# A change to a kernel

A Trainium2 kernel in Tile. Each change is traced through the code before it is run; then its result is given, and at the end why.

## The inputs

From the reference program:

~~~python
D_MODEL = 2048
BATCH = 1
SEQ = 512
DEPTH = 1
MIX_WIDTH = D_MODEL
ATTN_WIDTH = MIX_WIDTH // 2
LRU_WIDTH = MIX_WIDTH - ATTN_WIDTH
HEAD_DIM = 64
N_Q_HEADS = ATTN_WIDTH // HEAD_DIM
N_KV_HEADS = 4
Q_PER_KV = N_Q_HEADS // N_KV_HEADS
WINDOW = 128
BLOCK = 128
ROPE_THETA = 10000.0
LRU_BLOCK = 64
N_LRU_BLOCKS = LRU_WIDTH // LRU_BLOCK
CONV_WIDTH = 4
CONV_PAD_LEFT = 2
CONV_PAD_RIGHT = CONV_WIDTH - 1 - CONV_PAD_LEFT
LRU_C = 8.0
PEER_HEADS = 8
PEER_QDIM = 256
PEER_HALF = PEER_QDIM // 2
N_KEYS = 128
N_EXPERTS = N_KEYS * N_KEYS
PEER_TOPK = 16
PEER_CHUNK = 128
EPS = 1e-6
NEG = -1e30
Q_COLS = N_Q_HEADS * HEAD_DIM
KV_COLS = N_KV_HEADS * HEAD_DIM
IN_COLS = Q_COLS + 2 * KV_COLS + 2 * LRU_WIDTH
kernel_name = "hymba_swa_rglru_peer_encoder"
~~~

The reference program's inputs, by name, type and shape:

~~~text
x: float32 [1, 512, 2048]
g_mix: float32 [1, 2048]
w_in: float32 [1, 2048, 3584]
sink: float32 [1, 16]
conv_w: float32 [1, 4, 1024]
conv_b: float32 [1, 1024]
fwd_wa: float32 [1, 16, 64, 64]
fwd_ba: float32 [1, 1024]
fwd_wx: float32 [1, 16, 64, 64]
fwd_bx: float32 [1, 1024]
fwd_lam: float32 [1, 1024]
bwd_wa: float32 [1, 16, 64, 64]
bwd_ba: float32 [1, 1024]
bwd_wx: float32 [1, 16, 64, 64]
bwd_bx: float32 [1, 1024]
bwd_lam: float32 [1, 1024]
g_attn_out: float32 [1, 1024]
g_lru_out: float32 [1, 1024]
w_out: float32 [1, 2048, 2048]
g_ffn: float32 [1, 2048]
w_pq: float32 [1, 2048, 2048]
sub_k1: float32 [1, 8, 128, 128]
sub_k2: float32 [1, 8, 128, 128]
u_emb: float32 [1, 16384, 2048]
v_emb: float32 [1, 16384, 2048]
g_final: float32 [2048]
~~~

## The kernel

This version passes the check below. Parts that the changes do not touch are left out, as marked.

~~~python
from contextlib import ExitStack
import numpy as np
import concourse.bass as bass
import concourse.tile as tile
from concourse import mybir
from concourse._compat import with_exitstack
F32 = mybir.dt.float32
F32R = mybir.dt.float32r
I32 = mybir.dt.int32
U32 = mybir.dt.uint32
AF = mybir.ActivationFunctionType
ALU = mybir.AluOpType
AX = mybir.AxisListType
PSUM = bass.MemoryType.PSUM
DRAM = bass.MemoryType.DRAM
S = 512
D = 2048
KD = D // 128
NT = S // 128
EPS = 1e-6
NEG = -1e30
NQ = 16
NKV = 4
HD = 64
NH = 8
TOPK = 16
NSLOT = NH * TOPK
NBLK = 128
GRP = 4
NG = NBLK // GRP
DT = 3
DW = DT * 128
TB = 32
NTB = DW // TB
C_GMIX = 0
C_CW = 16
C_CB = 48
C_BA = 56
C_BX = 72
C_LAM = 88
C_GA = 104
C_GB = 112
NCOL = 120
# ... lines 44 to 67 left out
):
    nc = tc.nc
    V, A, P, T = nc.vector, nc.scalar, nc.gpsimd, nc.tensor
    def pool(name, bufs=1, side="left", **kw):
        es = ExitStack()
        p = es.enter_context(tc.tile_pool(name=name, bufs=bufs, side=side, reuse_waits="tile", **kw))
        ctx.callback(es.close)
        return p, es.close
    ctx.enter_context(tc.manual_schedule())
    const, _ = pool("const")
    rawp, _ = pool("raw", bufs=2)
    hip, _ = pool("hi", bufs=2)
    lop, _ = pool("lo", bufs=2)
    stat, _ = pool("stat", bufs=2)
    psA = ctx.enter_context(tc.tile_pool(name="psA", bufs=4, space=PSUM))
    psB = ctx.enter_context(tc.tile_pool(name="psB", bufs=2, space=PSUM))
    psC = ctx.enter_context(tc.tile_pool(name="psC", bufs=2, space=PSUM))
    dram = ctx.enter_context(tc.tile_pool(name="dram", bufs=1, space=DRAM))
    gd = dram.tile([128, NTB, NBLK, TB], F32, name="gd")
    id_sb = const.tile([128, 128], F32, name="id_sb")
    io_sb = const.tile([128, 128], F32, name="io_sb")
    eps_sb = const.tile([128, 1], F32, name="eps_sb")
    cols_sb = const.tile([128, NCOL], F32, name="cols_sb")
    def col(c):
        return cols_sb[:, c:c + 1]
    srcs = []
    w1_order = [0, 2]
    for ct in range(2, 8):
# ... lines 96 to 99 left out
    for c in (2, 0, 1):
        for kq in range(4):
            srcs.append((w2[c, kq], "p k c -> p (k c)"))
    for half in (1, 0):
        for c in range(4):
            for kq in range(2):
                srcs.append((w_out[c, 2 * half + kq], "p k c -> p (k c)"))
    for c in range(4):
        for kq in range(4):
            srcs.append((w_pq[c, kq], "p k c -> p (k c)"))
    vv = v_emb.rearrange("(g j e) (c n) -> g c e j n", j=GRP, e=128, n=512)
    def usrc(g):
        return [(u_t[g * GRP + j], None) for j in range(GRP)]
    def vsrc(g):
        return [(vv[g, c], "v") for c in range(4)]
    srcs += usrc(0) + usrc(1)
    for g in range(NG):
        srcs += vsrc(g)
        if g + 2 < NG:
            srcs += usrc(g + 2)
    N1 = 16
    st = {"next": 0, "split": 0, "n3": N1, "xp": None}
    parts = {}
    def split(i):
        src, how = srcs[i]
        raw = rawp.tile([128, D], F32, tag="raw", name="raw")
        if how == "v":
            nc.sync.dma_start(out=raw.rearrange("p (j n) -> p j n", j=GRP), in_=src)
        elif how is None:
            nc.sync.dma_start(out=raw, in_=src)
        else:
            nc.sync.dma_start(out=raw, in_=src.rearrange(how))
        extra = i < st["n3"] and i % 3 == 2
        hi = (st["xp"] if extra else hip).tile([128, D], F32R, tag="hi", name="hi")
        lo = (st["xp"] if extra else lop).tile([128, D], F32R, tag="lo", name="lo")
        A.copy(hi, raw)
        V.tensor_tensor(lo, raw, hi.bitcast(F32), op=ALU.subtract)
        parts[i] = (hi, lo)
    def ahead(n):
        while st["split"] < min(st["next"] + n, len(srcs)):
            split(st["split"])
            st["split"] += 1
    def take(n=2):
        ahead(3 if st["next"] + 2 < st["n3"] else n)
        i = st["next"]
        st["next"] += 1
        return parts.pop(i)
    def mm3(ps, ah, al, bh, bl, first, last):
        T.matmul(ps, ah, bh, start=first, stop=False)
        T.matmul(ps, ah, bl, start=False, stop=False)
        T.matmul(ps, al, bh, start=False, stop=last)
    def rstd_of(ssq, n, w=1):
        r = stat.tile([128, w], F32, tag=f"rstd{w}", name="rstd")
        A.activation(out=r, in_=ssq, func=AF.Sqrt, scale=1.0 / n, bias=eps_sb)
        V.reciprocal(out=r, in_=r)
        return r
    xgp, xg_close = pool("xg")
    ytl, ytl_close = pool("ytl", side="right")
# ... lines 158 to 160 left out
    xh = xgp.tile([128, KD, S], F32R, name="xh")
    xl = xgp.tile([128, KD, S], F32R, name="xl")
    ylh = ytl.tile([128, 8, S], F32R, name="ylh")
    yll = ytl.tile([128, 8, S], F32R, name="yll")
    rstd = const.tile([128, NT], F32, name="rstd")
    rstd8 = const.tile([128, NT], F32, name="rstd8")
    rstdb = const.tile([128, NT], F32, name="rstdb")
    rstda = const.tile([128, NT], F32, name="rstda")
    nc.sync.dma_start(out=cols_sb, in_=cols)
    V.memset(eps_sb, EPS)
    for u in range(4):
        raw = xsp.tile([128, D], F32, tag="xs", name="xs")
        nc.sync.dma_start(out=raw, in_=xt[u].rearrange("p k t -> p (k t)"))
        for kk in range(4):
# ... lines 175 to 184 left out
    P.dma_start(out=id_sb, in_=ident)
    P.dma_start(out=io_sb, in_=iota)
    ssq = stat.tile([128, NT], F32, name="ssq")
    for tt in range(NT):
        raw = xsp.tile([128, D], F32, tag="xs", name="xs")
        nc.sync.dma_start(out=raw, in_=x[tt * 128:(tt + 1) * 128, :])
        A.activation(out=raw, in_=raw, func=AF.Square, accum_out=ssq[:, tt:tt + 1])
    r4 = rstd_of(ssq, D, NT)
    V.tensor_copy(rstd, r4)
    V.tensor_scalar(out=rstd8, in0=r4, scalar1=HD ** -0.5, scalar2=None, op0=ALU.mult)
# ... lines 195 to 197 left out
    rbc = lru1.tile([128, S], F32, name="rbc")
    ones = lru1.tile([128, 128], F32, name="ones")
    sp2 = lru1.tile([128, 16], F32, name="sp2")
    sp4 = lru1.tile([128, 16], F32, name="sp4")
    hb = lru1.tile([128, 32], F32, name="hb")
    gwt = [lru1.tile([128, 4, 128], F32, name=f"gwt{i}") for i in range(2)]
    xrp = lru1.tile([128, S + 3], F32, name="xrp")
# ... lines 205 to 208 left out
    def load_gw(ct):
        t = gwt[ct % 2]
        P.dma_start(out=t[0:64, :, 0:64], in_=gw[ct, 0:64])
        P.dma_start(out=t[64:128, :, 64:128], in_=gw[ct, 64:128])
    load_gw(0)
    load_gw(1)
    V.tensor_scalar(out=hb, in0=cols_sb[:, C_BA:C_BA + 32], scalar1=0.5, scalar2=None, op0=ALU.mult)
    lam = cols_sb[:, C_LAM:C_LAM + 16]
    nl = lru2.tile([128, 16], F32, name="nl")
    sg = lru2.tile([128, 16], F32, name="sg")
    t1 = lru2.tile([128, 16], F32, name="t1")
    t2 = lru2.tile([128, 16], F32, name="t2")
    V.tensor_scalar(out=nl, in0=lam, scalar1=-1.0, scalar2=None, op0=ALU.mult)
    V.tensor_tensor(sg, lam, nl, op=ALU.min)
    A.activation(out=sg, in_=sg, func=AF.Sigmoid)
    V.tensor_scalar(out=t1, in0=sg, scalar1=-1.0, scalar2=2.0, op0=ALU.mult, op1=ALU.add)
    V.reciprocal(out=t1, in_=t1)
    V.tensor_tensor(t1, t1, sg, op=ALU.mult)
    V.tensor_tensor(t2, t1, t1, op=ALU.mult)
    V.tensor_scalar(out=sp2, in0=t2, scalar1=1.0 / 17, scalar2=None, op0=ALU.mult)
    for n in (15, 13, 11, 9, 7, 5, 3):
        V.scalar_tensor_tensor(out=sp2, in0=sp2, scalar=1.0 / n, in1=t2, op0=ALU.add, op1=ALU.mult)
    V.scalar_tensor_tensor(out=sp2, in0=sp2, scalar=1.0, in1=t1, op0=ALU.add, op1=ALU.mult)
    V.tensor_scalar(out=nl, in0=nl, scalar1=0.0, scalar2=None, op0=ALU.max)
    V.scalar_tensor_tensor(out=sp2, in0=sp2, scalar=2.0, in1=nl, op0=ALU.mult, op1=ALU.add)
    V.tensor_scalar(out=sp2, in0=sp2, scalar1=2.0, scalar2=None, op0=ALU.mult)
    V.tensor_scalar(out=sp4, in0=sp2, scalar1=-2.0, scalar2=None, op0=ALU.mult)
    def proj_cm(pp=psB, tag="B"):
        hi, lo = take()
        ps = pp.tile([128, S], F32, tag=tag, name="ps_cm")
        for k in range(KD):
            c = slice(k * 128, (k + 1) * 128)
            mm3(ps, hi[:, c], lo[:, c], xh[:, k, :], xl[:, k, :], k == 0, k == KD - 1)
        return ps
    ps_y = psC.tile([128, NT], F32, tag="C", name="ps_y")
    cvs, gls, gpss, seqs, hs, pend = {}, {}, {}, {}, {}, []
    def lru_conv(ct, ps):
        V.tensor_tensor(xrp[:, 2:2 + S], ps, rbc, op=ALU.mult)
        cv = lru2.tile([128, S], F32, tag="cv", name="cv", bufs=2)
        V.tensor_scalar(out=cv, in0=xrp[:, 0:S], scalar1=col(C_CW + ct), scalar2=col(C_CB + ct),
                        op0=ALU.mult, op1=ALU.add)
        for j in range(1, 4):
            V.scalar_tensor_tensor(out=cv, in0=xrp[:, j:j + S], scalar=col(C_CW + 8 * j + ct),
                                   in1=cv, op0=ALU.mult, op1=ALU.add)
        cvs[ct] = cv
    def lru_gates(ct):
        gps = []
        for g in range(4):
            p = psA.tile([128, S], F32, tag="A", name=f"ps_gate{g}")
            T.matmul(p, gwt[ct % 2][:, g, :], cvs[ct], start=True, stop=True)
            gps.append(p)
        gpss[ct] = gps
        if ct + 2 < 8:
            load_gw(ct + 2)
    def lru_act(ct):
        gps = gpss.pop(ct)
        q = []
        for d in range(2):
            c = 8 * d + ct
            e = lru2.tile([128, S], F32, tag=f"e{d}", name=f"e{d}")
            ti = lru2.tile([128, S], F32, tag=f"i{d}", name=f"i{d}")
            A.activation(out=e, in_=gps[2 * d], func=AF.Tanh, scale=0.5, bias=hb[:, c:c + 1])
            A.activation(out=ti, in_=gps[2 * d + 1], func=AF.Tanh, scale=0.5, bias=hb[:, 16 + c:17 + c])
            q.append([e, ti])
        for d in range(2):
            c = 8 * d + ct
            s = lru2.tile([128, S], F32, tag=f"s{d}", name=f"s{d}")
            A.activation(out=s, in_=q[d][0], func=AF.Tanh, scale=sp2[:, c:c + 1], bias=sp2[:, c:c + 1])
            q[d].append(s)
        for d in range(2):
            c = 8 * d + ct
            e = q[d][0]
            A.activation(out=e, in_=e, func=AF.Exp, scale=sp4[:, c:c + 1], bias=sp4[:, c:c + 1])
        for d in range(2):
            w = lru2.tile([128, S], F32, tag=f"w{d}", name=f"w{d}")
            A.activation(out=w, in_=q[d][2], func=AF.Sqrt)
            q[d].append(w)
        seqs[ct] = q
    def lru_scan(ct):
        q = seqs.pop(ct)
        cv = cvs.pop(ct)
        for e, ti, s, w in q:
            V.scalar_tensor_tensor(out=s, in0=e, scalar=1.0, in1=s, op0=ALU.add, op1=ALU.mult)
        for e, ti, s, w in q:
            V.scalar_tensor_tensor(out=w, in0=e, scalar=1.0, in1=w, op0=ALU.add, op1=ALU.mult)
        for e, ti, s, w in q:
            V.scalar_tensor_tensor(out=ti, in0=ti, scalar=1.0, in1=cv, op0=ALU.add, op1=ALU.mult)
        for e, ti, s, w in q:
            V.tensor_scalar(out=s, in0=s, scalar1=-1.0, scalar2=1.0, op0=ALU.mult, op1=ALU.add)
        for e, ti, s, w in q:
            V.scalar_tensor_tensor(out=w, in0=w, scalar=0.5, in1=ti, op0=ALU.mult, op1=ALU.mult)
        for d, (e, ti, s, w) in enumerate(q):
            sl = (slice(None), slice(None, None, -1)) if d else (slice(None), slice(None))
            V.tensor_tensor_scan(out=e[sl], data0=s[sl], data1=w[sl], initial=0.0, op0=ALU.mult, op1=ALU.add)
        h = lru2.tile([128, S], F32, tag="h", name="h", bufs=2)
        V.tensor_tensor(h, q[0][0], q[1][0], op=ALU.add)
        hs[ct] = h
    def lru_gelu(ct):
        A.activation(out=gls[ct], in_=gls[ct], func=AF.Gelu_apprx_tanh)
    def lru_out(ct):
        y, gl = hs.pop(ct), gls.pop(ct)
        V.tensor_tensor(y, y, gl, op=ALU.mult)
        ysq = lru2.tile([128, S], F32, tag="ysq", name="ysq")
        P.tensor_tensor(ysq, y, y, op=ALU.mult)
        A.activation(out=ylh[:, ct, :], in_=y, func=AF.Copy, scale=col(C_GB + ct))
        V.scalar_tensor_tensor(out=yll[:, ct, :], in0=y, scalar=col(C_GB + ct),
                               in1=ylh[:, ct, :].bitcast(F32), op0=ALU.mult, op1=ALU.subtract)
        pend.append((ct, ysq))
    def y_ssq(ct, ysq):
        for tt in range(NT):
            T.matmul(ps_y[:, tt:tt + 1], ysq[:, tt * 128:(tt + 1) * 128], ones[:, 0:1],
                     start=(ct == 0 and tt == 0), stop=(ct == 7 and tt == NT - 1))
    def gate_in(ct, ps):
        gl = lru2.tile([128, S], F32, tag="gl", name="gl", bufs=2)
        V.tensor_tensor(gl, ps, rbc, op=ALU.mult)
        gls[ct] = gl
    def flush_ssq():
        while pend:
            y_ssq(*pend.pop(0))
    ps_0 = proj_cm(psA, "A")
    ps_1 = proj_cm(psA, "A")
    ps_g = proj_cm()
    ps_rb = psC.tile([128, S], F32, tag="C", name="ps_rb")
    for tt in range(NT):
        rb = lru2.tile([128, 128], F32, tag="rb", name="rb", bufs=2)
        V.tensor_scalar(out=rb, in0=ones, scalar1=rstd[:, tt:tt + 1], scalar2=None, op0=ALU.mult)
        T.matmul(ps_rb[:, tt * 128:(tt + 1) * 128], rb, id_sb, start=True, stop=True)
    V.tensor_copy(rbc, ps_rb)
    lru_conv(0, ps_0)
    lru_gates(0)
    lru_act(0)
    lru_conv(1, ps_1)
    gate_in(0, ps_g)
    lru_scan(0)
    for ct in range(2, 9):
        if ct < 8:
            ps_r = proj_cm()
        else:
            ps_g = proj_cm()
        flush_ssq()
        lru_gates(ct - 1)
        lru_gelu(ct - 2)
        lru_act(ct - 1)
        if ct < 8:
# ... lines 353 to 358 left out
    def piece(c_units, lh, ll, outer=None):
        ps = [psA.tile([128, 512], F32, tag="A", name=f"ps_p{tt}") for tt in range(NT)]
        nk = 4 * c_units
        for kq in range(c_units):
            hi, lo = take()
            todo = [(kk, tt) for kk in range(4) for tt in range(NT)]
            if kq == 0 and outer:
                todo = [(kk, tt) for tt in outer for kk in range(4)]
            for kk, tt in todo:
                k = 4 * kq + kk
                c = slice(kk * 512, (kk + 1) * 512)
                mm3(ps[tt], lh(k, tt), ll(k, tt), hi[:, c], lo[:, c], k == 0, k == nk - 1)
            yield kq, ps
    def xsl(t):
        return lambda k, tt: t[:, k, tt * 128:(tt + 1) * 128]
    gen = piece(4, xsl(xh), xsl(xl))
    next(gen)
    lru_out(7)
    next(gen)
    flush_ssq()
    next(gen)
    ssqb = stat.tile([128, NT], F32, name="ssqb")
    V.tensor_copy(ssqb, ps_y)
    rb4 = rstd_of(ssqb, 1024, NT)
    V.tensor_copy(rstdb, rb4)
    lru2_close()
    lru1_close()
# ... lines 386 to 388 left out
    qT = qkp.tile([128, 8, S], F32, name="qT")
    kT = qkp.tile([128, NKV, S], F32, name="kT")
    vt = qkp.tile([128, NT, NKV * HD], F32, name="vt")
    rope_sb = qkp.tile([128, 2, NT, 32], F32, name="rope_sb")
    mask_sb = qkp.tile([128, 384], F32, name="mask_sb")
    sink_sb = qkp.tile([128, NQ], F32, name="sink_sb")
    P.dma_start(out=rope_sb, in_=rope)
    P.dma_start(out=mask_sb, in_=mask)
    P.dma_start(out=sink_sb, in_=sink.to_broadcast([128, NQ]))
    def do_rope(src, nh, tt, dst):
        def bc(i):
            return rope_sb[:, i, tt, :].unsqueeze(1).to_broadcast([128, nh, 32])
        s4 = src.rearrange("p (h two d) -> p h two d", two=2, d=32)
        x1, x2 = s4[:, :, 0, :], s4[:, :, 1, :]
        a = rop.tile([128, nh, 32], F32, tag="ra", name="ra")
        b = rop.tile([128, nh, 32], F32, tag="rb", name="rb")
        V.tensor_tensor(a, x1, bc(0), op=ALU.mult)
        P.tensor_tensor(b, x2, bc(1), op=ALU.mult)
        V.tensor_tensor(dst[:, :, 0:32], a, b, op=ALU.subtract)
        a2 = rop.tile([128, nh, 32], F32, tag="ra", name="ra2")
        b2 = rop.tile([128, nh, 32], F32, tag="rb", name="rb2_")
        V.tensor_tensor(a2, x2, bc(0), op=ALU.mult)
        P.tensor_tensor(b2, x1, bc(1), op=ALU.mult)
        V.tensor_tensor(dst[:, :, 32:64], a2, b2, op=ALU.add)
    def transposes(src, n, dst):
        pt = psC.tile([128, 512], F32, tag="C", name="pt")
        for j in range(n):
            T.transpose(pt[:, j * 128:(j + 1) * 128], src[:, j * 128:(j + 1) * 128], id_sb)
        A.copy(dst, pt[:, 0:n * 128].rearrange("p (j t) -> p j t", j=n))
    def k_evac(tt, ps):
        s = rop.tile([128, 512], F32, tag="st", name="st_k", bufs=4)
        A.activation(out=s[:, 0:256], in_=ps[:, 0:256], func=AF.Copy, scale=rstd[:, tt:tt + 1])
        A.activation(out=vt[:, tt, :], in_=ps[:, 256:512], func=AF.Copy, scale=rstd[:, tt:tt + 1])
        def rest():
            o = rop.tile([128, NKV, 2, HD], F32, tag="ro", name="ro_k")
            do_rope(s[:, 0:256], NKV, tt, o[:, :, 0, :])
            P.tensor_copy(o[:, :, 1, :], o[:, :, 0, :])
            return lambda: transposes(o.rearrange("p a b c -> p (a b c)"), 4, kT[:, :, tt * 128:(tt + 1) * 128])
        return rest
    def q_evac(c, tt, ps):
        s = rop.tile([128, 512], F32, tag="st", name="st_q", bufs=4)
        A.activation(out=s, in_=ps, func=AF.Copy, scale=rstd8[:, tt:tt + 1])
        def rest():
            o = rop.tile([128, 8, HD], F32, tag="ro", name="ro_q")
            do_rope(s, 8, tt, o)
            return lambda: transposes(o.rearrange("p a b -> p (a b)"), 4,
                                      qT[:, 4 * c:4 * c + 4, tt * 128:(tt + 1) * 128])
        return rest
    _, ps = next(gen)
    todo = [k_evac(tt, ps[tt]) for tt in range(NT)]
    for c in (0, 1):
        gen = piece(4, xsl(xh), xsl(xl))
        late = []
        for kq, ps in gen:
            for f in late:
                f()
            late = []
            if todo:
                late.append(todo.pop(0)())
        for f in late:
            f()
# ... lines 450 to 453 left out
    xg_close()
    x2p, _ = pool("x2")
    yta, yta_close = pool("yta")
    att, att_close = pool("att", bufs=2, side="right")
    att1, att1_close = pool("att1", bufs=1, side="right")
    x2 = x2p.tile([128, NT, D], F32, name="x2")
    yah = yta.tile([128, 8, S], F32R, name="yah")
    yal = yta.tile([128, 8, S], F32R, name="yal")
    P.dma_start(out=x2, in_=x.rearrange("(t p) d -> p t d", p=128))
    y_cur = {}
    ssqa = stat.tile([128, NT], F32, name="ssqa")
    def att_scores(n, pr):
        k0, k1 = max(n - 1, 0), min(n + 1, NT - 1)
        nk = (k1 - k0 + 1) * 128
        s = att.tile([128, 2, 384], F32, tag="s", name="s_att", bufs=4)
        for hh in range(2):
            ps = psB.tile([128, 512], F32, tag="B", name="ps_s")
            pl = slice(hh * 64, hh * 64 + 64)
            T.matmul(ps[:, 0:nk], qT[pl, pr, n * 128:(n + 1) * 128],
                     kT[pl, pr // 2, k0 * 128:k0 * 128 + nk], start=True, stop=True)
            mo = (k0 - n + 1) * 128
            V.tensor_tensor(s[:, hh, 0:nk], ps[:, 0:nk], mask_sb[:, mo:mo + nk], op=ALU.add)
        m = att.tile([128, 2], F32, tag="m", name="m_att", bufs=4)
        es = att.tile([128, 2], F32, tag="es", name="es", bufs=4)
        skv = sink_sb[:, 2 * pr:2 * pr + 2]
        V.tensor_reduce(out=m, in_=s[:, :, 0:nk], op=ALU.max, axis=AX.X)
        V.tensor_tensor(m, m, skv, op=ALU.max)
        V.tensor_tensor(es, skv, m, op=ALU.subtract)
        V.tensor_scalar(out=m, in0=m, scalar1=-1.0, scalar2=None, op0=ALU.mult)
        return dict(n=n, pr=pr, s=s, m=m, es=es, k0=k0, nk=nk)
    def att_exp(f):
        s, m, es, nk = f["s"], f["m"], f["es"], f["nk"]
        den = att.tile([128, 2], F32, tag="den", name="den", bufs=4)
        A.activation(out=es, in_=es, func=AF.Exp)
        for hh in range(2):
            A.activation(out=s[:, hh, 0:nk], in_=s[:, hh, 0:nk], func=AF.Exp, bias=m[:, hh:hh + 1],
                         accum_out=den[:, hh:hh + 1])
        f["den"] = den
    def att_tr(f):
        s, nk = f["s"], f["nk"]
        nb = nk // 128
        f["p"] = []
        for hh in range(2):
            pt = psC.tile([128, 512], F32, tag="C", name="pt_att")
            for b in range(nb):
                T.transpose(pt[:, b * 128:(b + 1) * 128], s[:, hh, b * 128:(b + 1) * 128], id_sb)
            p = att.tile([128, 384], F32, tag=f"p{hh}", name=f"p{hh}")
            A.copy(p[:, 0:nk], pt[:, 0:nk])
            f["p"].append(p)
    def att_pv(f):
        n, pr, den, es, k0, nb = f["n"], f["pr"], f["den"], f["es"], f["k0"], f["nk"] // 128
        ps = psB.tile([128, 512], F32, tag="B", name="ps_o")
        kv = pr // 2
        for hh in range(2):
            for b in range(nb):
                T.matmul(ps[:, hh * 64:hh * 64 + 64], f["p"][hh][:, b * 128:(b + 1) * 128],
                         vt[:, k0 + b, kv * 64:kv * 64 + 64], start=(b == 0), stop=(b == nb - 1))
        V.tensor_tensor(den, den, es, op=ALU.add)
        V.reciprocal(out=den, in_=den)
        if pr == 0:
            y_cur[n] = att1.tile([128, 8, 2, HD], F32, tag="ya", name="y_att")
        V.tensor_tensor(y_cur[n][:, pr], ps[:, 0:128].rearrange("p (a b) -> p a b", a=2),
                        den.unsqueeze(2).to_broadcast([128, 2, HD]), op=ALU.mult)
    def att_out(n):
        y = y_cur.pop(n).rearrange("p a b c -> p (a b c)")
        jk = att1.tile([128, 1024], F32, tag="jk", name="jk")
        A.activation(out=jk, in_=y, func=AF.Square, accum_out=ssqa[:, n:n + 1])
        for q in range(2):
            pt = psC.tile([128, 512], F32, tag="C", name="pt_y")
            for j in range(4):
                T.transpose(pt[:, j * 128:(j + 1) * 128], y[:, (4 * q + j) * 128:(4 * q + j + 1) * 128], id_sb)
            for j in range(4):
                k = 4 * q + j
                pj = pt[:, j * 128:(j + 1) * 128]
                d = slice(n * 128, (n + 1) * 128)
                A.activation(out=yah[:, k, d], in_=pj, func=AF.Copy, scale=col(C_GA + k))
                V.scalar_tensor_tensor(out=yal[:, k, d], in0=pj, scalar=col(C_GA + k),
                                       in1=yah[:, k, d].bitcast(F32), op0=ALU.mult, op1=ALU.subtract)
    def att_gen():
        prev = []
        for n in range(NT):
            for pr in range(8):
                f = att_scores(n, pr)
                prev.append(f)
                yield
                if len(prev) > 3:
                    g = prev.pop(0)
                    att_pv(g)
                    if g["pr"] == 7:
                        att_out(g["n"])
                yield
                if len(prev) > 2:
                    att_tr(prev[-3])
                att_exp(f)
                yield
        att_pv(prev[0])
        att_tr(prev[1])
        yield
        att_tr(prev[2])
        att_pv(prev[1])
        yield
        att_pv(prev[2])
        yield
        att_out(NT - 1)
    def add_piece(c, ps, r):
        for tt in range(NT):
            d = x2[:, tt, c * 512:(c + 1) * 512]
            V.scalar_tensor_tensor(out=d, in0=ps[tt], scalar=r[:, tt:tt + 1], in1=d, op0=ALU.mult, op1=ALU.add)
    ag = att_gen()
    for c in range(4):
        ps = [psA.tile([128, 512], F32, tag="A", name=f"ps_l{tt}") for tt in range(NT)]
        for kq in range(2):
            hi, lo = take()
            for kk in range(4):
                k = 4 * kq + kk
                cc = slice(kk * 512, (kk + 1) * 512)
                for tt in range(NT):
                    d = slice(tt * 128, (tt + 1) * 128)
                    mm3(ps[tt], ylh[:, k, d], yll[:, k, d], hi[:, cc], lo[:, cc], k == 0, k == 7)
                    if k == 7 and tt == NT - 1:
                        add_piece(c, ps, rstdb)
                    if tt < 3:
                        next(ag, None)
    for _ in ag:
        pass
    ra4 = rstd_of(ssqa, 1024, NT)
    V.tensor_copy(rstda, ra4)
    att1_close()
    att_close()
    qk_close()
    ytl_close()
    xnp, _ = pool("xn", side="right")
    H1 = xnp.tile([128, KD, DW], F32R, name="H1")
    L1 = xnp.tile([128, KD, DW], F32R, name="L1")
    xn0 = xnp.tile([128, D], F32, name="xn0")
    uap, _ = pool("ua", bufs=GRP, side="right")
    gbp, gb_close = pool("gb", side="right")
    gbc = gbp.tile([128, D], F32, name="gbc")
    P.dma_start(out=gbc, in_=g_ffn.to_broadcast([128, D]))
    sq4 = gbp.tile([128, NT, 4], F32, name="sq4")
    jk4 = gbp.tile([128, 512], F32, name="jk4")
    def sq_piece(c, tt):
        A.activation(out=jk4, in_=x2[:, tt, c * 512:(c + 1) * 512], func=AF.Square, accum_out=sq4[:, tt, c:c + 1])
    def add_tile(c, tt, p, r):
        d = x2[:, tt, c * 512:(c + 1) * 512]
        V.scalar_tensor_tensor(out=d, in0=p, scalar=r[:, tt:tt + 1], in1=d, op0=ALU.mult, op1=ALU.add)
        sq_piece(c, tt)
    def norm_tile(tt):
        xn = xn0 if tt == 0 else gbp.tile([128, D], F32, tag="xn", name="xn")
        sq = stat.tile([128, 1], F32, tag="sqx", name="sqx")
        V.tensor_reduce(out=sq, in_=sq4[:, tt, :], op=ALU.add, axis=AX.X)
        r = rstd_of(sq, D)
        V.scalar_tensor_tensor(out=xn, in0=x2[:, tt, :], scalar=r, in1=gbc, op0=ALU.mult, op1=ALU.mult)
        return xn
    def xnt_tile(tt, xn):
        for q in range(4):
            pt = psC.tile([128, 512], F32, tag="C", name="pt_x")
            for j in range(4):
                T.transpose(pt[:, j * 128:(j + 1) * 128], xn[:, (4 * q + j) * 128:(4 * q + j + 1) * 128], id_sb)
            if tt == 0:
                hd, ld = H0[:, 4 * q:4 * q + 4, :], L0[:, 4 * q:4 * q + 4, :]
            else:
                d = slice((tt - 1) * 128, tt * 128)
                hd, ld = H1[:, 4 * q:4 * q + 4, d], L1[:, 4 * q:4 * q + 4, d]
            p3 = pt.rearrange("p (j t) -> p j t", j=4)
            A.copy(hd, p3)
            V.tensor_tensor(ld, p3, hd.bitcast(F32), op=ALU.subtract)
    for c in range(3):
        for kq, ps in piece(2, xsl(yah), xsl(yal)):
            pass
        for tt in range(NT):
            add_tile(c, tt, ps[tt], rstda)
    un = [take(), take(1)]
    order = (1, 2, 3, 0)
    done = []
    for tt in order:
        p = psA.tile([128, 512], F32, tag="A", name=f"ps_z{tt}")
        d = slice(tt * 128, (tt + 1) * 128)
        for k in range(8):
            hi, lo = un[k // 4]
            cc = slice((k % 4) * 512, (k % 4 + 1) * 512)
            mm3(p, yah[:, k, d], yal[:, k, d], hi[:, cc], lo[:, cc], k == 0, k == 7)
        add_tile(3, tt, p, rstda)
        if done:
            xnt_tile(*done.pop(0))
        done.append((tt, norm_tile(tt)))
    yta_close()
    lst, _ = pool("lst")
    ga1p, _ = pool("ga1", bufs=GRP)
    lst2, lst2_close = pool("lst2")
    h0p, h0_close = pool("h0")
    idx = lst.tile([128, NSLOT], I32, name="idx")
    gate0 = lst.tile([128, NSLOT], F32, name="gate0")
    i1f = lst2.tile([128, NT, NSLOT], F32, name="i1f")
    i2f = lst2.tile([128, NT, NSLOT], F32, name="i2f")
    gts = lst2.tile([128, NT, NSLOT], F32, name="gts")
    H0 = h0p.tile([128, KD, 128], F32R, name="H0")
    L0 = h0p.tile([128, KD, 128], F32R, name="L0")
    xnt_tile(*done.pop(0))
    gb_close()
    def xh_of(t0, t1):
        return lambda k, tt: t0[:, k, :] if tt == 0 else t1[:, k, (tt - 1) * 128:tt * 128]
    rt1, rt1_close = pool("rt1")
    rt2, rt2_close = pool("rt2", bufs=2)
    sk_sb = rt1.tile([128, 16, 128], F32, name="sk_sb")
    P.dma_start(out=sk_sb, in_=sk)
    io16 = io_sb[:, 0:16].unsqueeze(1).to_broadcast([128, 32, 16])
    def route_pe(c, tt, q):
        qt = rt1.tile([128, 4, 128], F32, tag="qt", name="qt")
        transposes(q, 4, qt)
        ps = psB.tile([128, 512], F32, tag="B", name="ps_sc")
        for j in range(4):
            T.matmul(ps[:, j * 128:(j + 1) * 128], qt[:, j, :], sk_sb[:, 4 * c + j, :], start=True, stop=True)
        sc = rt2.tile([128, 4, 128], F32, tag="sc", name="sc")
        A.copy(sc.rearrange("p a b -> p (a b)"), ps)
        return sc
    def top16(srcs_):
        for src, val, ind in srcs_:
            V.max(out=val[:, 0:8], in_=src)
        for src, val, ind in srcs_:
            V.max_index(out=ind[:, 0:8], in_max=val[:, 0:8], in_values=src)
        for src, val, ind in srcs_:
            V.match_replace(out=src, in_to_replace=val[:, 0:8], in_values=src, imm_value=-3.0e38)
        for src, val, ind in srcs_:
            V.max(out=val[:, 8:16], in_=src)
        for src, val, ind in srcs_:
            V.max_index(out=ind[:, 8:16], in_max=val[:, 8:16], in_values=src)
    late = []
    def resolve1():
        for d, eq, tf, s in late:
            V.tensor_scalar(out=eq, in0=eq, scalar1=0.0, scalar2=None, op0=ALU.is_equal)
            for h in range(2):
                P.tensor_tensor(eq[:, 16 * h:16 * h + 16, :], eq[:, 16 * h:16 * h + 16, :],
                                tf[:, 2 * h + s, :].unsqueeze(1).to_broadcast([128, 16, 16]), op=ALU.mult)
    def resolve2():
        for d, eq, tf, s in late:
            V.tensor_reduce(out=d, in_=eq, op=ALU.add, axis=AX.X)
        late.clear()
    def route_dve(c, tt, sc):
        resolve1()
        tv = rt2.tile([128, 4, 16], F32, tag="tv", name="tv")
        ti = rt2.tile([128, 4, 16], U32, tag="ti", name="ti")
        tf = rt2.tile([128, 4, 16], F32, tag="tf", name="tf")
        top16([(sc[:, j, :], tv[:, j, :], ti[:, j, :]) for j in range(4)])
        V.tensor_copy(tf, ti)
        cand = rt1.tile([128, 2, 256], F32, tag="cand", name="cand")
        v4 = tv.rearrange("p (h s) k -> p h s k", s=2)
        for h in range(2):
            V.tensor_tensor(cand[:, h, :].rearrange("p (a b) -> p a b", a=16),
                            v4[:, h, 0, :].unsqueeze(2).to_broadcast([128, 16, 16]),
                            v4[:, h, 1, :].unsqueeze(1).to_broadcast([128, 16, 16]), op=ALU.add)
        pos = rt2.tile([128, 2, 16], U32, tag="pos", name="pos")
        h0 = 2 * c * 16
        top16([(cand[:, h, :], gts[:, tt, h0 + 16 * h:h0 + 16 * h + 16], pos[:, h, :]) for h in range(2)])
        pa = rt2.tile([128, 2, 32], U32, tag="pa", name="pa")
        pf = rt2.tile([128, 2, 32], F32, tag="pf", name="pf")
        pos2 = pos.rearrange("p a b -> p (a b)")
        V.tensor_scalar(out=pa[:, 0, :], in0=pos2, scalar1=4, scalar2=None, op0=ALU.logical_shift_right)
        V.tensor_scalar(out=pa[:, 1, :], in0=pos2, scalar1=15, scalar2=None, op0=ALU.bitwise_and)
        resolve2()
        V.tensor_copy(pf, pa)
        for s, dst in ((0, i1f), (1, i2f)):
            eq = rt1.tile([128, 32, 16], F32, tag=f"eq{s}", name="eq")
            P.tensor_tensor(eq, pf[:, s, :].unsqueeze(2).to_broadcast([128, 32, 16]), io16, op=ALU.subtract)
            late.append((dst[:, tt, h0:h0 + 32], eq, tf, s))
    queue = []
    def route_step():
        if queue:
            f = queue.pop(0)
            sc = route_pe(*f)
            route_dve(f[0], f[1], sc)
    for c in range(4):
        for kq, ps in piece(4, xh_of(H0, H1), xh_of(L0, L1), order if c == 0 else None):
            if kq < 3:
                route_step()
        qs = []
        for tt in range(NT):
            if tt == 3:
                route_step()
            q = rt1.tile([128, 512], F32, tag=f"q{tt}", name=f"q{tt}")
            A.copy(q, ps[tt])
            qs.append((c, tt, q))
        queue += qs
    def softmax_gates():
        g3 = gts.rearrange("p t (h k) -> p (t h) k", h=NH)
        n = NT * NH
        sm = rt1.tile([128, n], F32, name="sm")
        V.tensor_reduce(out=sm, in_=g3, op=ALU.max, axis=AX.X)
        V.tensor_tensor(g3, g3, sm.unsqueeze(2).to_broadcast([128, n, TOPK]), op=ALU.subtract)
        A.activation(out=gts, in_=gts, func=AF.Exp)
        V.tensor_reduce(out=sm, in_=g3, op=ALU.add, axis=AX.X)
        V.reciprocal(out=sm, in_=sm)
        V.tensor_tensor(g3, g3, sm.unsqueeze(2).to_broadcast([128, n, TOPK]), op=ALU.mult)
    def u_block(b):
        hi, lo = take()
        ps = psB.tile([128, 512], F32, tag="B", name="ps_u")
        for k in range(KD):
            c = slice(k * 128, (k + 1) * 128)
            mm3(ps[:, 0:DW], hi[:, c], lo[:, c], H1[:, k, :], L1[:, k, :], k == 0, k == KD - 1)
        return ps
    acts = {}
    def gelu_block(b, ps):
        p = ga1p if b // GRP == 1 else uap
        ga = p.tile([128, DW], F32, tag="ga", name="ga")
        A.activation(out=ga, in_=ps[:, 0:DW], func=AF.Gelu_apprx_tanh)
        acts[b] = ga
    for j in range(GRP):
        ps = u_block(j)
        route_step()
        gelu_block(j, ps)
    resolve1()
    for j in range(2):
        ps = u_block(GRP + j)
        gelu_block(GRP + j, ps)
    resolve2()
    softmax_gates()
    V.tensor_copy(gate0, gts[:, 0, :])
    ef = rt1.tile([128, NSLOT], F32, name="ef")
    V.scalar_tensor_tensor(out=ef, in0=i1f[:, 0, :], scalar=128.0, in1=i2f[:, 0, :], op0=ALU.mult, op1=ALU.add)
    V.tensor_copy(idx, ef)
    rt2_close()
    rt1_close()
    h0_close()
    gsp, gs_close = pool("gst", bufs=2)
    oh, oh_close = pool("oh", bufs=2)
    NB = 4
    def g_lists(tt):
        lt = oh.tile([128, 3, 128], F32, tag="lt", name="lt")
        pt = psC.tile([128, 512], F32, tag="C", name="pt_l")
        for j, src in enumerate((i1f, i2f, gts)):
            T.transpose(pt[:, j * 128:(j + 1) * 128], src[:, tt, :], id_sb)
        A.copy(lt.rearrange("p a b -> p (a b)"), pt[:, 0:384])
        return lt
    def g_onehot(lt, ta, n):
        B = oh.tile([128, NB, 128], F32, tag="B", name="ohB", bufs=5)
        P.tensor_tensor(B, io_sb.unsqueeze(1).to_broadcast([128, NB, 128]),
                        lt[:, 1, ta:ta + NB].unsqueeze(2).to_broadcast([128, NB, 128]), op=ALU.subtract)
        if n % 3 == 2:
            V.tensor_scalar(out=B, in0=B, scalar1=0.0, scalar2=None, op0=ALU.is_equal)
        else:
            A.activation(out=B, in_=B, func=AF.Abs)
            A.activation(out=B, in_=B, func=AF.Relu, scale=-1.0, bias=1.0)
        return B
    def g_tokens():
        lts = {}
        steps = [(tt, t) for tt in range(1, NT) for t in range(0, 128, NB)]
        ready = []
        def ahead_onehot(n):
            while len(ready) < 3 and n + len(ready) < len(steps):
                m = n + len(ready)
                tt, ta = steps[m]
                if tt not in lts:
                    lts[tt] = g_lists(tt)
                ready.append(g_onehot(lts[tt], ta, m))
        evac = []
        def flush_evac():
            while evac:
                stg, o, ps, dst = evac.pop(0)
                A.copy(stg[:, :, o:o + NB], ps.rearrange("p t i -> p i t"))
                if dst is not None:
                    nc.sync.dma_start(out=dst, in_=stg)
        for n, (tt, ta) in enumerate(steps):
            ahead_onehot(n)
            lt, B = lts[tt], ready.pop(0)
            if ta % TB == 0:
                stg = gsp.tile([128, NBLK, TB], F32, tag="stg", name="stg")
            ps = psC.tile([128, NB, 128], F32, tag="C", name="ps_G")
            Ao = oh.tile([128, NB, 128], F32, tag="A", name="ohA")
            for t in range(NB):
                tk = ta + t
                V.tensor_scalar(out=Ao[:, t, :], in0=io_sb, scalar1=lt[:, 0, tk:tk + 1],
                                scalar2=lt[:, 2, tk:tk + 1], op0=ALU.is_equal, op1=ALU.mult)
                T.matmul(ps[:, t, :], B[:, t, :], Ao[:, t, :], start=True, stop=True)
            flush_evac()
            last = (ta + NB) % TB == 0
            evac.append((stg, ta % TB, ps, gd[:, (tt - 1) * (128 // TB) + ta // TB] if last else None))
            yield
        flush_evac()
    gt_gen = g_tokens()
    nstep = DW // NB
    for j in range(2):
        for _ in range(nstep // 3):
            next(gt_gen, None)
        ps = u_block(GRP + 2 + j)
        gelu_block(GRP + 2 + j, ps)
    for _ in gt_gen:
        pass
    oh_close()
    gs_close()
    lst2_close()
    wp, w_close = pool("w", bufs=2)
    gat, gat_close = pool("gat", bufs=3, side="right")
    sml, sml_close = pool("sml", bufs=2)
    def gather_gen():
        a_t, w_t = {}, {}
        def u_step(h, k):
            s = h * TOPK + k
            if k == 0:
                a_t[h] = sml.tile([128, TOPK], F32, tag="act", name="act")
            g = gat.tile([128, D], F32, tag="gat", name="gu")
            P.indirect_dma_start(out=g, out_offset=None, in_=u_emb,
                                 in_offset=bass.IndirectOffsetOnAxis(ap=idx[:, s:s + 1], axis=0))
            V.scalar_tensor_tensor(out=g, in0=g, scalar=1.0, in1=xn0, op0=ALU.mult, op1=ALU.mult,
                                   accum_out=a_t[h][:, k:k + 1])
        def act_step(h):
            w = sml.tile([128, TOPK], F32, tag="w", name="w")
            A.activation(out=w, in_=a_t.pop(h), func=AF.Gelu_apprx_tanh)
            V.tensor_tensor(w, w, gate0[:, h * TOPK:(h + 1) * TOPK], op=ALU.mult)
            w_t[h] = w
        def v_step(h, k):
            s = h * TOPK + k
            g = gat.tile([128, D], F32, tag="gat", name="gv")
            P.indirect_dma_start(out=g, out_offset=None, in_=v_emb,
                                 in_offset=bass.IndirectOffsetOnAxis(ap=idx[:, s:s + 1], axis=0))
            V.scalar_tensor_tensor(out=x2[:, 0, :], in0=g, scalar=w_t[h][:, k:k + 1], in1=x2[:, 0, :],
                                   op0=ALU.mult, op1=ALU.add)
        for h in range(NH + 1):
            for k in range(TOPK):
                if h < NH:
                    u_step(h, k)
                    yield
                if h > 0:
                    v_step(h - 1, k)
# ... lines 877 to 880 left out
    def load_g(g):
        t = wp.tile([128, NTB, GRP, TB], F32, tag="G", name="G", bufs=1)
        nc.sync.dma_start(out=t, in_=gd[:, :, g * GRP:(g + 1) * GRP, :])
        return t
    def weigh(b, G, Wh, Wl):
        j = b % GRP
        ga = acts.pop(b)
        V.tensor_tensor(ga.rearrange("p (a t) -> p a t", t=TB), ga.rearrange("p (a t) -> p a t", t=TB),
                        G[:, :, j, :], op=ALU.mult)
        A.copy(Wh[:, j, :], ga)
        V.tensor_tensor(Wl[:, j, :], ga, Wh[:, j, :].bitcast(F32), op=ALU.subtract)
    def new_w():
        Wh = wp.tile([128, GRP, DW], F32R, tag="Wh", name="Wh")
        Wl = wp.tile([128, GRP, DW], F32R, tag="Wl", name="Wl")
        return Wh, Wl
    def v_unit(c, W):
        Wh, Wl = W
        hi, lo = take()
        ps = []
        for tt in range(DT):
            if tt < 2:
                ps.append(psA.tile([128, 512], F32, tag="A", name="ps_v"))
            else:
                ps.append(psC.tile([128, 512], F32, tag="C", name="ps_v2"))
# ... lines 905 to 910 left out
    def v_add(c, ps):
        for tt in range(DT):
            d = x2[:, tt + 1, c * 512:(c + 1) * 512]
            V.tensor_tensor(d, ps[tt], d, op=ALU.add)
    def tick():
        next(gg, None)
    Ws = {}
    def weigh_group(g):
        G = load_g(g)
        Ws[g] = new_w()
        for j in range(GRP):
            weigh(g * GRP + j, G, *Ws[g])
    weigh_group(0)
    weigh_group(1)
    for g in range(NG):
        W = Ws.pop(g)
        n2 = g + 2 < NG
        for c in range(4):
# ... lines 929 to 933 left out
            if c == 1 and n2:
                G = load_g(g + 2)
# ... lines 936 to 943 left out
    for _ in gg:
        pass
    gf = rawp.tile([128, D], F32, tag="raw", name="gf")
    P.dma_start(out=gf, in_=g_final.to_broadcast([128, D]))
    for tt in (0, 1, 2, 3):
        o = gat.tile([128, D], F32, tag="gat", name="o")
        sq = stat.tile([128, 1], F32, tag="sqx", name="sqf")
        A.activation(out=o, in_=x2[:, tt, :], func=AF.Square, accum_out=sq)
        r = rstd_of(sq, D)
        V.scalar_tensor_tensor(out=o, in0=x2[:, tt, :], scalar=r, in1=gf, op0=ALU.mult, op1=ALU.mult)
# ... lines 954 to 962 left out
    def cm(v):
        return v.reshape(-1, 128).T
# ... lines 965 to 968 left out
    ], axis=1)
# ... lines 970 to 972 left out
    def pieces(w):
        n = w.shape[1] // 512
        return w.reshape(4, 4, 128, n, 512).transpose(3, 0, 2, 1, 4)
# ... lines 976 to 997 left out
_INS = ["x", "xt", "cols", "w1", "w2", "gw", "sink", "w_out", "w_pq", "sk", "u_t", "u_emb", "v_emb",
        "g_ffn", "g_final", "ident", "iota", "rope", "mask"]
_OUTS = [((S, D), "float32")]
def kernel(**inputs):
# ... lines 1002 to 1006 left out
    for name in _INS:
        a = lay[name]
        arrays[f"in_{name}_dram"] = a
        args.append(nc.dram_tensor(f"in_{name}_dram", a.shape, mybir.dt.from_np(a.dtype), kind="ExternalInput").ap())
    for i, (shape, dtype) in enumerate(_OUTS):
        dt = mybir.dt.from_np(np.dtype(dtype))
        args.append(nc.dram_tensor(f"out_{i}_dram", shape, dt, kind="ExternalOutput").ap())
# ... lines 1014 to 1018 left out
~~~

## The check

Each version is built for the chip and then run in the instruction-level simulator with its race detector on. The run must end, and the outputs must be finite and agree with the reference within bounds. A version can fail by a data race, a semaphore race, a deadlock, NaN or inf, wrong values, a read of memory that it has not written, or a refusal by the build. The simulator fills memory that was never written with NaN and refuses most reads of bytes that still belong to an earlier tile. Tile gives a tile its slot at its first write; tiles of one tag take their slots in the order in which the code first writes them, while other ready work may be reordered; a deadlock over slots is found when the kernel is built.

## Change 1, to the kernel above

~~~diff
--- before.py
+++ after.py
@@ -118,6 +118,9 @@
         if g + 2 < NG:
             srcs += usrc(g + 2)
     N1 = 16
+    U_P3 = 16 + 12
+    U_P5 = U_P3 + 16
+    on_pool = set(range(U_P3, U_P3 + 8)) | set(range(U_P5 + 1, U_P5 + 16, 2))
     st = {"next": 0, "split": 0, "n3": N1, "xp": None}
     parts = {}
     def split(i):
@@ -133,7 +136,7 @@
         hi = (st["xp"] if extra else hip).tile([128, D], F32R, tag="hi", name="hi")
         lo = (st["xp"] if extra else lop).tile([128, D], F32R, tag="lo", name="lo")
         A.copy(hi, raw)
-        V.tensor_tensor(lo, raw, hi.bitcast(F32), op=ALU.subtract)
+        (P if i in on_pool else V).tensor_tensor(lo, raw, hi.bitcast(F32), op=ALU.subtract)
         parts[i] = (hi, lo)
     def ahead(n):
         while st["split"] < min(st["next"] + n, len(srcs)):
@@ -341,12 +344,12 @@
     gate_in(0, ps_g)
     lru_scan(0)
     for ct in range(2, 9):
+        lru_gates(ct - 1)
         if ct < 8:
             ps_r = proj_cm()
         else:
             ps_g = proj_cm()
         flush_ssq()
-        lru_gates(ct - 1)
         lru_gelu(ct - 2)
         lru_act(ct - 1)
         if ct < 8:
@@ -365,6 +368,8 @@
             if kq == 0 and outer:
                 todo = [(kk, tt) for tt in outer for kk in range(4)]
             for kk, tt in todo:
+                if kq == 0 and outer and kk == 0:
+                    piece_hook(tt)
                 k = 4 * kq + kk
                 c = slice(kk * 512, (kk + 1) * 512)
                 mm3(ps[tt], lh(k, tt), ll(k, tt), hi[:, c], lo[:, c], k == 0, k == nk - 1)
@@ -462,6 +467,7 @@
     P.dma_start(out=x2, in_=x.rearrange("(t p) d -> p t d", p=128))
     y_cur = {}
     ssqa = stat.tile([128, NT], F32, name="ssqa")
+    ssqh = stat.tile([128, NT, 2], F32, name="ssqh")
     def att_scores(n, pr):
         k0, k1 = max(n - 1, 0), min(n + 1, NT - 1)
         nk = (k1 - k0 + 1) * 128
@@ -516,21 +522,24 @@
                         den.unsqueeze(2).to_broadcast([128, 2, HD]), op=ALU.mult)
     def att_out(n):
         y = y_cur.pop(n).rearrange("p a b c -> p (a b c)")
-        jk = att1.tile([128, 1024], F32, tag="jk", name="jk")
-        A.activation(out=jk, in_=y, func=AF.Square, accum_out=ssqa[:, n:n + 1])
         for q in range(2):
-            pt = psC.tile([128, 512], F32, tag="C", name="pt_y")
-            for j in range(4):
-                T.transpose(pt[:, j * 128:(j + 1) * 128], y[:, (4 * q + j) * 128:(4 * q + j + 1) * 128], id_sb)
-            for j in range(4):
-                k = 4 * q + j
-                pj = pt[:, j * 128:(j + 1) * 128]
-                d = slice(n * 128, (n + 1) * 128)
-                A.activation(out=yah[:, k, d], in_=pj, func=AF.Copy, scale=col(C_GA + k))
-                V.scalar_tensor_tensor(out=yal[:, k, d], in0=pj, scalar=col(C_GA + k),
-                                       in1=yah[:, k, d].bitcast(F32), op0=ALU.mult, op1=ALU.subtract)
+            jk = att1.tile([128, 512], F32, tag="jk", name="jk")
+            A.activation(out=jk, in_=y[:, q * 512:(q + 1) * 512], func=AF.Square, accum_out=ssqh[:, n, q:q + 1])
+        return n, y
+    def att_yt(n, y, q):
+        pt = psC.tile([128, 512], F32, tag="C", name="pt_y")
+        for j in range(4):
+            T.transpose(pt[:, j * 128:(j + 1) * 128], y[:, (4 * q + j) * 128:(4 * q + j + 1) * 128], id_sb)
+        yt = att1.tile([128, 4, 128], F32, tag="yt", name="yt")
+        V.tensor_tensor(yt, pt.rearrange("p (j t) -> p j t", j=4),
+                        cols_sb[:, C_GA + 4 * q:C_GA + 4 * q + 4].unsqueeze(2).to_broadcast([128, 4, 128]),
+                        op=ALU.mult)
+        d = (slice(None), slice(4 * q, 4 * q + 4), slice(n * 128, (n + 1) * 128))
+        A.copy(yah[d], yt)
+        P.tensor_tensor(yal[d], yt, yah[d].bitcast(F32), op=ALU.subtract)
     def att_gen():
         prev = []
+        outs = []
         for n in range(NT):
             for pr in range(8):
                 f = att_scores(n, pr)
@@ -540,11 +549,15 @@
                     g = prev.pop(0)
                     att_pv(g)
                     if g["pr"] == 7:
-                        att_out(g["n"])
+                        o = att_out(g["n"])
+                        outs = [(*o, 0), (*o, 1)]
                 yield
                 if len(prev) > 2:
                     att_tr(prev[-3])
                 att_exp(f)
+                if outs and g["pr"] != 7:
+                    yield
+                    att_yt(*outs.pop(0))
                 yield
         att_pv(prev[0])
         att_tr(prev[1])
@@ -553,12 +566,14 @@
         att_pv(prev[1])
         yield
         att_pv(prev[2])
+        o = att_out(NT - 1)
         yield
-        att_out(NT - 1)
-    def add_piece(c, ps, r):
-        for tt in range(NT):
-            d = x2[:, tt, c * 512:(c + 1) * 512]
-            V.scalar_tensor_tensor(out=d, in0=ps[tt], scalar=r[:, tt:tt + 1], in1=d, op0=ALU.mult, op1=ALU.add)
+        att_yt(*o, 0)
+        yield
+        att_yt(*o, 1)
+    def add_tile0(c, tt, p, r):
+        d = x2[:, tt, c * 512:(c + 1) * 512]
+        V.scalar_tensor_tensor(out=d, in0=p, scalar=r[:, tt:tt + 1], in1=d, op0=ALU.mult, op1=ALU.add)
     ag = att_gen()
     for c in range(4):
         ps = [psA.tile([128, 512], F32, tag="A", name=f"ps_l{tt}") for tt in range(NT)]
@@ -570,12 +585,13 @@
                 for tt in range(NT):
                     d = slice(tt * 128, (tt + 1) * 128)
                     mm3(ps[tt], ylh[:, k, d], yll[:, k, d], hi[:, cc], lo[:, cc], k == 0, k == 7)
-                    if k == 7 and tt == NT - 1:
-                        add_piece(c, ps, rstdb)
+                    if k == 7:
+                        add_tile0(c, tt, ps[tt], rstdb)
                     if tt < 3:
                         next(ag, None)
     for _ in ag:
         pass
+    V.tensor_reduce(out=ssqa, in_=ssqh, op=ALU.add, axis=AX.X)
     ra4 = rstd_of(ssqa, 1024, NT)
     V.tensor_copy(rstda, ra4)
     att1_close()
@@ -599,11 +615,14 @@
         V.scalar_tensor_tensor(out=d, in0=p, scalar=r[:, tt:tt + 1], in1=d, op0=ALU.mult, op1=ALU.add)
         sq_piece(c, tt)
     def norm_tile(tt):
-        xn = xn0 if tt == 0 else gbp.tile([128, D], F32, tag="xn", name="xn")
+        xn = xn0 if tt == 0 else gbp.tile([128, D], F32, tag="xn", name="xn", bufs=2)
         sq = stat.tile([128, 1], F32, tag="sqx", name="sqx")
         V.tensor_reduce(out=sq, in_=sq4[:, tt, :], op=ALU.add, axis=AX.X)
         r = rstd_of(sq, D)
-        V.scalar_tensor_tensor(out=xn, in0=x2[:, tt, :], scalar=r, in1=gbc, op0=ALU.mult, op1=ALU.mult)
+        for q in range(2):
+            h = slice(q * 1024, (q + 1) * 1024)
+            V.scalar_tensor_tensor(out=xn[:, h], in0=x2[:, tt, h], scalar=r, in1=gbc[:, h],
+                                   op0=ALU.mult, op1=ALU.mult)
         return xn
     def xnt_tile(tt, xn):
         for q in range(4):
@@ -634,7 +653,7 @@
             cc = slice((k % 4) * 512, (k % 4 + 1) * 512)
             mm3(p, yah[:, k, d], yal[:, k, d], hi[:, cc], lo[:, cc], k == 0, k == 7)
         add_tile(3, tt, p, rstda)
-        if done:
+        if len(done) > 1:
             xnt_tile(*done.pop(0))
         done.append((tt, norm_tile(tt)))
     yta_close()
@@ -649,10 +668,14 @@
     gts = lst2.tile([128, NT, NSLOT], F32, name="gts")
     H0 = h0p.tile([128, KD, 128], F32R, name="H0")
     L0 = h0p.tile([128, KD, 128], F32R, name="L0")
-    xnt_tile(*done.pop(0))
-    gb_close()
+    def piece_hook(tt):
+        while done and done[0][0] in order[:order.index(tt) + 1]:
+            xnt_tile(*done.pop(0))
     def xh_of(t0, t1):
         return lambda k, tt: t0[:, k, :] if tt == 0 else t1[:, k, (tt - 1) * 128:tt * 128]
+    pieces0 = piece(4, xh_of(H0, H1), xh_of(L0, L1), order)
+    next(pieces0)
+    gb_close()
     rt1, rt1_close = pool("rt1")
     rt2, rt2_close = pool("rt2", bufs=2)
     sk_sb = rt1.tile([128, 16, 128], F32, name="sk_sb")
@@ -723,7 +746,8 @@
             sc = route_pe(*f)
             route_dve(f[0], f[1], sc)
     for c in range(4):
-        for kq, ps in piece(4, xh_of(H0, H1), xh_of(L0, L1), order if c == 0 else None):
+        pc = pieces0 if c == 0 else piece(4, xh_of(H0, H1), xh_of(L0, L1))
+        for kq, ps in pc:
             if kq < 3:
                 route_step()
         qs = []
@@ -762,11 +786,12 @@
         route_step()
         gelu_block(j, ps)
     resolve1()
-    for j in range(2):
-        ps = u_block(GRP + j)
-        gelu_block(GRP + j, ps)
+    ps = u_block(GRP)
+    gelu_block(GRP, ps)
     resolve2()
     softmax_gates()
+    ps = u_block(GRP + 1)
+    gelu_block(GRP + 1, ps)
     V.tensor_copy(gate0, gts[:, 0, :])
     ef = rt1.tile([128, NSLOT], F32, name="ef")
     V.scalar_tensor_tensor(out=ef, in0=i1f[:, 0, :], scalar=128.0, in1=i2f[:, 0, :], op0=ALU.mult, op1=ALU.add)
@@ -785,7 +810,7 @@
         A.copy(lt.rearrange("p a b -> p (a b)"), pt[:, 0:384])
         return lt
     def g_onehot(lt, ta, n):
-        B = oh.tile([128, NB, 128], F32, tag="B", name="ohB", bufs=5)
+        B = oh.tile([128, NB, 128], F32, tag="B", name="ohB", bufs=4)
         P.tensor_tensor(B, io_sb.unsqueeze(1).to_broadcast([128, NB, 128]),
                         lt[:, 1, ta:ta + NB].unsqueeze(2).to_broadcast([128, NB, 128]), op=ALU.subtract)
         if n % 3 == 2:
@@ -817,8 +842,8 @@
             lt, B = lts[tt], ready.pop(0)
             if ta % TB == 0:
                 stg = gsp.tile([128, NBLK, TB], F32, tag="stg", name="stg")
-            ps = psC.tile([128, NB, 128], F32, tag="C", name="ps_G")
-            Ao = oh.tile([128, NB, 128], F32, tag="A", name="ohA")
+            ps = psA.tile([128, NB, 128], F32, tag="A", name="ps_G")
+            Ao = oh.tile([128, NB, 128], F32, tag="A", name="ohA", bufs=3)
             for t in range(NB):
                 tk = ta + t
                 V.tensor_scalar(out=Ao[:, t, :], in0=io_sb, scalar1=lt[:, 0, tk:tk + 1],
@@ -830,14 +855,11 @@
             yield
         flush_evac()
     gt_gen = g_tokens()
-    nstep = DW // NB
-    for j in range(2):
-        for _ in range(nstep // 3):
-            next(gt_gen, None)
-        ps = u_block(GRP + 2 + j)
-        gelu_block(GRP + 2 + j, ps)
     for _ in gt_gen:
         pass
+    for j in range(2, GRP):
+        ps = u_block(GRP + j)
+        gelu_block(GRP + j, ps)
     oh_close()
     gs_close()
     lst2_close()
~~~

### Trace

**Step 1. Hunks in order.**
- `on_pool`: the `lo` subtraction moves to GpSimd for source indices 28..35 and odd 45..59. Touches raw/hi/lo.
- LRU loop: `lru_gates(ct - 1)` moves ahead of `proj_cm()`. Touches psA, `gwt`, `cvs`.
- `piece`: calls `piece_hook(tt)` when `outer` is set.
- `ssqh` [128,4,2], new in `stat`.
- `att_out` split: `jk` is halved, transposes move to `att_yt`, new tag `yt`; touches psC, `yah`, `yal`, and tag `ya`.
- `att_gen`: deferred `outs`, extra yields, new tail.
- `add_tile0` per tile; `ssqa` reduced from `ssqh`.
- `norm_tile`: `xn` gets bufs=2 and the write is halved; `xnt_tile` lags by two.
- Last `xnt_tile` calls go into the hook; `pieces0` is started before `gb_close()`.
- One u_block goes after `softmax_gates`.
- One-hot `B` 5→4, `ohA` 2→3, `ps_G` to psA; the last two u_blocks follow the whole generator.

**Step 2. Pool subtraction.** `srcs` counts: w1 16 (0..15), w2 12 (16..27), w_out 16 (28..43), w_pq 16 (44..59). So 28..35 is w_out half 1 and 45..59 odd lies in w_pq. All three operands are SBUF tiles, and the Trainium skill (PSUM page) bars GpSimd only from PSUM. `hi` is written by `A.copy(hi, raw)` first, and both dependencies are tracked tile accesses. `extra` needs i < 16, so `xp` is not involved. No fault here.

**Step 3. Gates moved.** At ct=2, `lru_gates(1)` reads `cvs[1]`, set by `lru_conv(1, ps_1)` before the loop. Its four psA tiles need the gates of channel 0 read, which `lru_act(0)` did earlier in the code. At ct=5 the same holds with `lru_act(4)` from the ct=4 trip. At ct=8, `lru_gates(7)` needs `cvs[7]`; lines 353–358, which store convolutions, are left out, but the old code read the same entry within the same trip before those lines, so it already existed at the trip's start. `load_gw(ct + 2)` writes `gwt[ct % 2]` after the matmuls that read it. Closes.

**Step 4. ssqh and att_yt operands.** For n=0..3, q=0,1 the activation writes `ssqh[:, n, q:q + 1]`, so all eight columns exist before `V.tensor_reduce(out=ssqa, in_=ssqh...)`, which follows `for _ in ag`. In `att_yt` the vector multiply has one PSUM tensor, `pt`, and one SBUF broadcast. The GpSimd subtraction reads `yt` and `yah`, both SBUF. Legal operands.

**Step 5. Does `y` live long enough for the deferred transposes?** The tile is made in `att_pv`:
`if pr == 0: y_cur[n] = att1.tile([128, 8, 2, HD], F32, tag="ya", name="y_att")`.
The pool is `pool("att1", bufs=1, side="right")`, and the diff leaves both alone: tag `ya` has one slot.

Run of the generator around n=0→1. At f=(1,2), `prev` is (0,7),(1,0),(1,1),(1,2). The pop gives g=(0,7); `att_pv` finishes y(0), `att_out(0)` squares it, and `outs` gets two entries. Because `g["pr"] != 7` is false, no `att_yt` runs this trip.

At f=(1,3) the pop gives g=(1,0). `att_pv` runs at once, takes a new `y_att`, and writes it:
`V.tensor_tensor(y_cur[n][:, pr], ps[:, 0:128]...`.
Only after that, past `att_tr`, `att_exp` and a yield, does `att_yt(0, y, 0)` transpose the old y(0). The second, `att_yt(0, y, 1)`, comes in trip f=(1,4).

So the first write of y(1) stands ahead of eight transposes that still read y(0), with one slot between them. The slot is released only after all accessors of y(0), those eight included.

**Step 6. Can the eight transposes get past the blocked write?** The kernel enters `tc.manual_schedule()`, so the written order is taken for each engine.
- V: the write of y(1) waits for `att_yt(0,…,1)`'s transposes. Everything later on V stands behind it; the Trainium skill (PSUM page) calls the VectorE queue strict FIFO.
- That write is also the reader of `ps_o` (1,0), so one of psB's two slots stays held.
- T: transposes of `att_tr` and of `att_yt(0,…,0)` may issue. Then `att_scores(1,4)` comes before `att_yt(0,…,1)`. Its hh=0 matmul takes the other psB slot; its hh=1 matmul needs a slot that only V frees, through the mask add (behind the blocked write) or through `ps_o`.
- The mm3 calls between yields also go to T and do not help V.

T waits for V at the hh=1 score; V waits for the transposes behind that score on T. This is a closed cycle. In the passing version `att_out(g["n"])` held the transposes directly after `att_pv(0,7)`, ahead of the pr=0 write, so the cycle was absent.

**Step 7. Would reordering open it?** If ready work could be moved freely on T and V, the second set of transposes depends only on y(0) and a psC slot. The psC slot of `att_yt(0,…,0)` is freed by its multiply, which stands after the blocked write on V as well, but could be moved too. So a freely reordering scheduler could escape; the manual schedule makes that unlikely. The same pattern recurs at n=1→2 and 2→3. The tail for n=3 has no following y tile and is sound.

**Step 8. Norm and hook.** `order` is (1,2,3,0). tt=1: `done` empty, norm 1. tt=2: length 1, norm 2 in the second `xn` slot. tt=3: length 2, `xnt_tile` for 1, then norm 3. tt=0: `xnt_tile` for 2, norm 0 into `xn0`. Left over: 3 and 0. In `piece` the hook at tt=1 and tt=2 pops nothing; at tt=3 it pops 3; at tt=0 it pops 0, after `H0` and `L0` are made and before their matmuls. `gb_close()` follows `next(pieces0)`, so `xn` is read first. Only `pieces0` passes `outer`, so the late name `piece_hook` is bound by then.

Space while `yta` is open, in KiB: raw/hi/lo 48, x2 32, yta 32, xn pool 56, ua 6, gb about 26, const and stat about 2: some 202 of about 208. To bytes where it is near: the named large tiles are 49152+32768+32768+57344+6144+26688 = 204864, const and stat under 3000, against about 212,800. It fits.

**Step 9. Remaining hunks.** `u_block(GRP + 1)` uses psB and `H1`, independent of `softmax_gates`. For one-hots, `B` has 4 slots and at most 3 are ready plus one in use; `B` and `ohA` together keep 7 tiles, as before. `ps_G` in psA has four slots, evacuated by `flush_evac` one step later. `range(2, GRP)` gives blocks 6 and 7, as before. Nothing wrong in these.

**Step 10. Weighing.** One fault stands: single-slot tag `ya` is rewritten ahead of the deferred reads of its previous tile. Program order makes it a cycle of V, T and the slot release, met at n=1 in attention and found at the build. The lesser alternative is that reordering saves it, after which nothing else found would fail. Forecast: deadlock.

Verdict before the run: it deadlocks (chance of passing: 8 in 100).

### Result

The version deadlocked.

~~~text
DeadlockException: Deadlock detected!
Tile y_att_3073 (needed by I-3074, InstTensorTensor from kernel.py::521) is waiting for a slot of tag 'ya' of pool 'att1' (bufs=1); all of that tag's slots are held by y_att_2668.
Tile ps_s_3122 (needed by I-3123, InstMatmult from kernel.py::478) is waiting for a slot of tag 'B' of pool 'psB' (bufs=2); all of that tag's slots are held by ps_o_3064, ps_s_3119.
Tile raw_3729 (needed by I-3730, InstDMACopy from kernel.py::134) is waiting for a slot of tag 'raw' (without tag= or offset=, a tile's tag is its name) of pool 'raw' (bufs=2); all of that tag's slots are held by raw_3307, raw_3521.
If the tiles on a line above must be live at the same time, raise bufs= for their tag or give some of them another tag.
  line 1036, in kernel: with tile.TileContext(nc) as tc:
~~~

## Trying a fix

Steps 5 and 6 found it: y_att_3073, written by I-3074, waits for the only `ya` slot, held by y_att_2668. ps_s_3122 waits in `psB` behind ps_o_3064 and ps_s_3119. Both `att_yt` calls must precede the pr=0 write.

~~~diff
--- before.py
+++ after.py
@@ -556,5 +556,5 @@
                     att_tr(prev[-3])
                 att_exp(f)
-                if outs and g["pr"] != 7:
+                while outs:
                     yield
                     att_yt(*outs.pop(0))
~~~

Both transpose sets now follow `att_exp` in the trip that pops pr=7, so every read of the old y stands before the next trip's `att_pv` rewrites `ya`. The total of yields is unchanged and no byte is added. The single `yt` slot is freed by earlier A and P work. The remaining risk is a later fault that the build had not reached, such as slots at the hook. Chance of passing: 86 in 100.

The patched version passed the check.

The run confirms that the patch cures the fault for the check; it was not run on a chip. The try's "must" is too strong: keeping the new order with a second `ya` slot would also remove this wait, though that is untested. Given up is the spread of the two `att_yt` calls over separate trips: both now precede the next trip's `att_scores`. No other printed place needs mending. No run tested the other hunks alone.

## Why change 1 failed

A slot is held until its tile's last access, and on engines kept in written order a first write that needs the slot cannot stand ahead of a reader that those engines reach only after it. The rule comes from the message and the code. Before the change, `att_out(g["n"])` directly after `att_pv(g)` protected the single `ya` slot. The `raw` wait was a consequence, not a second fault: the patch leaves that tag as it was, and the patched version passed.

On a chip. The build stops while the instructions are being ordered, so no program exists and nothing reaches a chip.

The trace in hindsight. Steps 5 and 6 decided it, and they hold: the blocked `y_att` and the second score of a pair agree with the message.

Step 6 assumed that the manual schedule takes the written order, and step 7 left open that "a freely reordering scheduler could escape"; the result settles that the builder did not escape. Steps 2 and 3 rest partly on left-out lines: whether `st["n3"]` stays 16, and where later convolutions are stored. The patched version keeps the hunks of both steps, so they do not fail this check in that version. Step 3 also names the wrong call: the trip with ct=4 runs `lru_act(ct - 1)`, which is `lru_act(3)`, not `lru_act(4)`. That call reads the gates of channel 3 before `lru_gates(4)` at ct=5, so the step's conclusion stands.

To carry over. When reads of a tile are postponed, check whether the first write that reuses its slot (with one slot, that of the next tile of the tag) now stands before the last postponed read. If it does, follow what that blocked write holds on its engine and in PSUM.
